# A change to a kernel

A Trainium2 kernel in raw Bass. Each change is traced through the code before it is run; then its result is given, and at the end why.

## The inputs

From the reference program:

~~~python
D_MODEL = 1024
BATCH = 1
SEQ = 256
DEPTH = 2
EXPAND = 2
D_INNER = EXPAND * D_MODEL
POOL_WINDOWS = (2, 4, 8, 16)
N_POOL_GROUPS = len(POOL_WINDOWS)
POOL_GROUP_DIM = D_INNER // N_POOL_GROUPS
HEAD_DIM = 128
N_HEADS = D_INNER // HEAD_DIM
MOBA_BLOCK = 256
MOBA_TOPK = 3
Q_CHUNK = 16
ROPE_THETA = 10000.0
EPS = 1e-6
N_MIXERS = 2
kernel_name = "hybrid_pool_moba_gated"
_drawn_inputs = setup_inputs
def setup_inputs(seed: int = 0) -> dict:
    key = jax.random.key(seed)
    ks = jax.random.split(key, 12)
    f32 = jnp.float32
    nrm = jax.random.normal
    x = nrm(ks[0], (BATCH, SEQ, D_MODEL), f32)
    norm0 = 1.0 + 0.02 * nrm(ks[1], (D_MODEL,), f32)
    w_in0 = nrm(ks[2], (D_MODEL, 2 * D_INNER), f32) * D_MODEL ** -0.5
    w_pool0 = nrm(ks[3], (N_POOL_GROUPS, POOL_GROUP_DIM, POOL_GROUP_DIM), f32) * POOL_GROUP_DIM ** -0.5
    pool_scale0 = 1.0 + 0.02 * nrm(ks[4], (D_INNER,), f32)
    w_out0 = nrm(ks[5], (D_INNER, D_MODEL), f32) * D_INNER ** -0.5
    norm1 = 1.0 + 0.02 * nrm(ks[6], (D_MODEL,), f32)
    w_in1 = nrm(ks[7], (D_MODEL, 4 * D_INNER), f32) * D_MODEL ** -0.5
    q_norm1 = 1.0 + 0.02 * nrm(ks[8], (HEAD_DIM,), f32)
    k_norm1 = 1.0 + 0.02 * nrm(ks[9], (HEAD_DIM,), f32)
    w_out1 = nrm(ks[10], (D_INNER, D_MODEL), f32) * D_INNER ** -0.5
    return {"x": x,
            "norm0": norm0, "w_in0": w_in0, "w_pool0": w_pool0,
            "pool_scale0": pool_scale0, "w_out0": w_out0,
            "norm1": norm1, "w_in1": w_in1, "q_norm1": q_norm1,
            "k_norm1": k_norm1, "w_out1": w_out1}
def setup_inputs(seed=0):
    import zlib
    import numpy as np
    out = dict(_drawn_inputs(seed))
    spreads = {}
    factors = {'norm0': 3.919, 'pool_scale0': 6.169, 'norm1': 8.0, 'q_norm1': 8.0, 'k_norm1': 8.0}
    for name, (base, spread) in spreads.items():
        noise = np.random.default_rng([zlib.crc32(name.encode()), seed]).standard_normal(out[name].shape)
        drawn = base * np.exp(spread * noise) if base else spread * noise
        out[name] = __import__('jax').numpy.asarray(drawn.astype(out[name].dtype))
    for name, factor in factors.items():
        out[name] = (out[name] * factor).astype(out[name].dtype)
    return out
~~~

## The kernel

This version passes the check below. Parts that the changes do not touch are left out, as marked.

~~~python
from contextlib import ExitStack
import numpy as np
import concourse.bass as bass
from concourse import mybir
F32 = mybir.dt.float32
F32R = mybir.dt.float32r
BF16 = mybir.dt.bfloat16
ALU = mybir.AluOpType
ACT = mybir.ActivationFunctionType
AX_X = mybir.AxisListType.X
P = 128
SEQ = 256
D_MODEL = 1024
D_INNER = 2048
HEAD_DIM = 128
POOL_WINDOWS = (2, 4, 8, 16)
ROPE_THETA = 10000.0
EPS = 1e-6
TT = SEQ // P
KD = D_MODEL // P
KI = D_INNER // P
COLS = 512
GK = 4
GROUPS = D_INNER // COLS
HPG = COLS // HEAD_DIM
RING = 4
EDGE = max(POOL_WINDOWS)
BAND = P + EDGE
MASKED = -1e30
N_POOL = 4 * GROUPS
N_OUT0 = N_POOL + GROUPS
N_L1 = N_OUT0 + 2 * (KI // GK)
N_OUT1 = N_L1 + 8 * GROUPS
N_END = N_OUT1 + 8
OUT1_ORDER = [(0, 0), (0, 1), (0, 2), (1, 0), (1, 1), (1, 2), (0, 3), (1, 3)]
C_POOL = 0
C_EDGE = C_POOL + GROUPS * BAND
C_COS = C_EDGE + GROUPS * EDGE
C_SIN = C_COS + TT * HEAD_DIM
C_MASK = C_SIN + TT * HEAD_DIM
C_END = C_MASK + P
def constant_tables():
    s, t = np.arange(P)[:, None], np.arange(BAND)[None, :]
    pool = np.zeros((P, GROUPS, BAND), np.float32)
    edge = np.zeros((P, GROUPS, EDGE), np.float32)
    for g, w in enumerate(POOL_WINDOWS):
        inside = ((t - s >= 0) & (t - s < w)).astype(np.float32)
        own = (t == s).astype(np.float32)
        pool[:, g] = inside / np.float32(w) - own
        count = np.minimum(np.arange(EDGE) + 1, w).astype(np.float32)
        edge[:, g] = inside[:, :EDGE] / count - own[:, :EDGE]
    inv = np.float32(ROPE_THETA) ** (-np.arange(0, HEAD_DIM, 2, dtype=np.float32) / np.float32(HEAD_DIM))
    ang = np.arange(SEQ, dtype=np.float32)[:, None] * inv[None, :].astype(np.float32)
    cos, sin = np.cos(ang), np.sin(ang)
    cos2 = np.concatenate([cos, cos], 1).reshape(TT, P, HEAD_DIM).transpose(1, 0, 2)
    sin2 = np.concatenate([-sin, sin], 1).reshape(TT, P, HEAD_DIM).transpose(1, 0, 2)
    mask = np.where(np.arange(P)[None, :] <= np.arange(P)[:, None], 0.0, MASKED)
    parts = [pool, edge, cos2, sin2, mask]
    table = np.concatenate([a.reshape(P, -1) for a in parts], 1).astype(np.float32)
    assert table.shape[1] == C_END
    return table, np.eye(P, dtype=np.float32)
class Chain:
    def __init__(self, eng, sem):
        self.eng, self.sem, self.base, self.made = eng, sem, 0, 0
    def mark(self, ins):
        ins.then_inc(self.sem, 1)
        self.made += 1
        return self.base + self.made
    def wait(self, value):
        self.eng.wait_ge(self.sem, value)
    def done(self, ins):
        self.wait(self.mark(ins))
    def rebase(self, base):
        self.base, self.made = base, 0
def bass_hybrid_trunk(nc, x, norm0, w_in0, w_pool0, pool_scale0, w_out0, norm1, w_in1,
                      q_norm1, k_norm1, w_out1, table, eye, out):
    with ExitStack() as ctx:
        def sb(name, shape, dt=F32):
            return ctx.enter_context(nc.sbuf_tensor(name, shape, dt))
        def sem(name):
            return ctx.enter_context(nc.semaphore(name))
        raw = sb("raw", [P, RING, GK * COLS])
        w_hi = sb("w_hi", [P, RING, GK * COLS], F32R)
        w_lo = sb("w_lo", [P, RING, GK * COLS], F32R)
        xs = sb("xs", [P, TT, D_MODEL])
        hT_hi = sb("hT_hi", [P, KD, SEQ], F32R)
        hT_lo = sb("hT_lo", [P, KD, SEQ], F32R)
        aT_hi = sb("aT_hi", [P, KI, SEQ], F32R)
        aT_lo = sb("aT_lo", [P, KI, SEQ], F32R)
        wide = sb("wide", [P, TT, D_INNER])
        u_hi = sb("u_hi", [P, TT, COLS], F32R)
        u_lo = sb("u_lo", [P, TT, COLS], F32R)
        band = sb("band", [P, GROUPS, BAND], F32R)
        edge_hi = sb("edge_hi", [P, GROUPS, EDGE], F32R)
        edge_lo = sb("edge_lo", [P, GROUPS, EDGE], F32R)
        ysb = sb("ysb", [P, 2, TT, COLS])
        k_s = sb("k_s", [P, TT, COLS])
        qT = sb("qT", [P, HPG, SEQ])
# ... lines 99 to 105 left out
        vec_rows = qT[0:32, 0, 0:P]
# ... lines 107 to 115 left out
        qk_mean = sb("qk_mean", [P, 2, TT, HPG])
# ... lines 117 to 119 left out
        row_sum = sb("row_sum", [P, HPG, TT])
        row_inv = sb("row_inv", [P, HPG, TT])
        o_scale = sb("o_scale", [P, HPG, TT])
        gate1 = wide[:, :, 0:COLS]
        scratch = [wide[:, :, COLS:2 * COLS], wide[:, :, 2 * COLS:3 * COLS]]
        qk = [wide[:, :, 3 * COLS:4 * COLS], k_s[:, :, :]]
        y1 = ysb[:, 0]
        v_s = ysb[:, 1]
        staged = wide[:, :, :].rearrange("p t n -> p (t n)")
        gain_q = staged[:, C_END:C_END + HEAD_DIM]
        gain_k = staged[:, C_END + HEAD_DIM:C_END + 2 * HEAD_DIM]
        acc = [[ctx.enter_context(nc.psum_tensor(f"acc{b}{t}", [P, COLS], F32)) for t in range(TT)] for b in range(2)]
        aux = [ctx.enter_context(nc.psum_tensor(f"aux{i}", [P, COLS], F32)) for i in range(4)]
        raw_landed = [sem(f"raw_landed{i}") for i in range(RING)]
        eye_landed, gains_landed, table_landed = sem("eye_landed"), sem("gains_landed"), sem("table_landed")
        x_landed = [sem(f"x_landed{t}") for t in range(TT)]
        hi_first = sem("hi_first")
        hi_made = sem("hi_made")
        w_split = sem("w_split")
        w_used = sem("w_used")
        tile0_ready = sem("tile0_ready")
        gains_turned, gains_made = sem("gains_turned"), sem("gains_made")
        tables_made, poolmat_made = sem("tables_made"), sem("poolmat_made")
        sumsq_made, rstd_made = sem("sumsq_made"), sem("rstd_made")
        h_turned, h_hi, h_split = sem("h_turned"), sem("h_hi"), sem("h_split")
        u_hi_made, u_split = sem("u_hi_made"), sem("u_split")
        pooled, pooled_hi, pooled_split = sem("pooled"), sem("pooled_hi"), sem("pooled_split")
        tanh_made, gate_made = sem("tanh_made"), sem("gate_made")
        y0_made = sem("y0_made")
        y_turned, y_hi, y_split = sem("y_turned"), sem("y_hi"), sem("y_split")
        x1_made = sem("x1_made")
        qkv_out = [sem("q_out"), sem("k_out"), sem("v_out")]
# ... lines 152 to 158 left out
        scores_ready, bias_made, exp_made = sem("scores_ready"), sem("bias_made"), sem("exp_made")
        p_turned, pT_made, o_ready, y1_made = sem("p_turned"), sem("pT_made"), sem("o_ready"), sem("y1_made")
        out_made, out_stored = sem("out_made"), sem("out_stored")
        dve_chain, pool_chain, act_chain = sem("dve_chain"), sem("pool_chain"), sem("act_chain")
        block = ctx.enter_context(nc.Block())
        def product_ready(eng, t, i, n):
            if t == 0:
                eng.wait_ge(tile0_ready, i + 1)
            else:
                eng.wait_ge(w_used, n + 1)
        w_in0_v = w_in0.rearrange("(k p) n -> p k n", p=P)
# ... lines 170 to 173 left out
        def _(sp):
            def load(slot, src, n=None):
                if n is not None:
                    sp.wait_ge(w_split, n - RING + 1)
                sp.dma_start(raw[:, slot, :].rearrange("p (k n) -> p k n", k=GK), src).then_inc(raw_landed[slot], 16)
            def load_in0(g, first=False):
                for j in range(4):
                    src = w_in0_v[:, (j % 2) * GK:(j % 2 + 1) * GK, bass.ds((j // 2) * D_INNER + g * COLS, COLS)]
                    load(j, src, None if first else 4 * g + j)
            load_in0(0, first=True)
            with sp.Fori(1, GROUPS) as g:
                load_in0(g)
            for g in range(GROUPS):
                load(g, w_pool0[g].rearrange("(k p) n -> p k n", p=P), N_POOL + g)
            for h in range(2):
                for q in range(4):
                    load(q, w_out0_v[:, q * GK:(q + 1) * GK, h * COLS:(h + 1) * COLS], N_OUT0 + 4 * h + q)
            with sp.Fori(0, GROUPS) as g:
                for j in range(8):
                    src = w_in1_v[:, (j % 2) * GK:(j % 2 + 1) * GK, bass.ds((j // 2) * D_INNER + g * COLS, COLS)]
                    load(j % RING, src, N_L1 + 8 * g + j)
            for i, (h, q) in enumerate(OUT1_ORDER):
                load(i % RING, w_out1_v[:, q * GK:(q + 1) * GK, h * COLS:(h + 1) * COLS], N_OUT1 + i)
            for i in range(2 * TT):
                h, t = i // TT, i % TT
                sp.wait_ge(out_made, i + 1)
                sp.dma_start(out[0, t * P:(t + 1) * P, h * COLS:(h + 1) * COLS],
                             ysb[:, h, t, :]).then_inc(out_stored, 16)
            sp.wait_ge(out_stored, 16 * 2 * TT)
        @block.gpsimd
        def _(pool):
            chain = Chain(pool, pool_chain)
            chain.done(pool.memset(minus_half[:, :], -0.5))
            chain.done(pool.memset(head_eps[:, :, :], HEAD_DIM * EPS))
            chain.done(pool.memset(head_root[:, :, :], HEAD_DIM ** 0.5))
            for n in range(RING - 1):
                pool.wait_ge(raw_landed[n], 16)
                pool.tensor_scalar(w_hi[:, n, :], raw[:, n, :], 1.0, 1.0, ALU.mult, ALU.mult).then_inc(hi_first, 1)
            def row_norm(times):
                pool.wait_ge(sumsq_made, 2 * TT * times)
                chain.done(pool.tensor_tensor(mean[:, :], sumsq[:, :, 0], sumsq[:, :, 1], ALU.add))
                chain.done(pool.tensor_scalar(mean[:, :], mean[:, :], 1.0 / D_MODEL, EPS, ALU.mult, ALU.add))
                chain.done(pool.tensor_tensor(rstd[:, :], mean[:, :], minus_half[:, 0:TT], ALU.pow))
                pool.tensor_scalar(rstd_half[:, :], rstd[:, :], 0.5, 1.0, ALU.mult, ALU.mult).then_inc(rstd_made, 1)
            row_norm(1)
            pool.wait_ge(table_landed, 3 * 16)
            chain.done(pool.tensor_scalar(band[:, :, :].rearrange("p g n -> p (g n)"), staged[:, C_POOL:C_EDGE],
                                          1.0, 1.0, ALU.mult, ALU.mult))
            chain.done(pool.tensor_scalar(edge_hi[:, :, :].rearrange("p g n -> p (g n)"), staged[:, C_EDGE:C_COS],
                                          1.0, 1.0, ALU.mult, ALU.mult))
            pool.tensor_tensor(edge_lo[:, :, :].rearrange("p g n -> p (g n)"), staged[:, C_EDGE:C_COS],
                               edge_hi[:, :, :].bitcast(F32).rearrange("p g n -> p (g n)"),
                               ALU.subtract).then_inc(poolmat_made, 1)
            pool.tensor_copy(mask_b[:, :], staged[:, C_MASK:C_END])
            pool.wait_ge(eye_landed, 16)
            pool.tensor_copy(ident_b[:, :], ident[:, :])
            half = HEAD_DIM // 2
            for i, gain in enumerate((gain_q, gain_k)):
                for t in range(TT):
# ... lines 233 to 236 left out
                    last = pool.tensor_tensor(rope_tab[:, 2 * i + 1, t, half:], sin[:, half:], gain[:, 0:half],
                                              ALU.mult)
            last.then_inc(tables_made, 1)
            row_norm(2)
            def norm_rope(g, i, first=False):
                v = qk[i]
                pool.wait_ge(qkv_out[i], TT * (g + 1))
                pool.tensor_tensor(scratch[i], v, v, ALU.mult).then_inc(squared[i], 1)
                pool.wait_ge(summed[i], g + 1)
                chain.done(pool.tensor_tensor(qk_mean[:, i], qk_sum[:, i], head_eps[:, :, :], ALU.add))
                if i == 0 and not first:
                    pool.wait_ge(exp_made, HPG * g)
                scaled = pool.tensor_tensor(qk_rstd[:, i], qk_mean[:, i],
                                            minus_half[:, :].rearrange("p (t h) -> p t h", t=TT), ALU.pow)
# ... lines 251 to 280 left out
        @block.scalar
        def _(act):
            act.dma_start(ident[:, :], eye).then_inc(eye_landed, 16)
            act.dma_start(vec_rows[0:KD, :], norm0.rearrange("(k p) -> k p", p=P)).then_inc(gains_landed, 16)
            act.dma_start(vec_rows[KD:2 * KD, :], norm1.rearrange("(k p) -> k p", p=P)).then_inc(gains_landed, 16)
            act.dma_start(vec_rows[2 * KD:, :], pool_scale0.rearrange("(k p) -> k p", p=P)).then_inc(gains_landed, 16)
            for t in range(TT):
                act.dma_start(xs[:, t, :], x[0, t * P:(t + 1) * P, :]).then_inc(x_landed[t], 16)
            act.dma_start(staged[:, 0:C_END], table).then_inc(table_landed, 16)
            act.dma_start(gain_q, q_norm1.partition_broadcast(P)).then_inc(table_landed, 16)
            act.dma_start(gain_k, k_norm1.partition_broadcast(P)).then_inc(table_landed, 16)
            def weight_hi(n, slot, landed):
                act.wait_ge(raw_landed[slot], landed)
                act.wait_ge(w_used, n - RING + 1)
                act.activation(w_hi[:, slot, :], raw[:, slot, :], ACT.Copy).then_inc(hi_made, 1)
            def static_hi(n):
                weight_hi(n, n % RING, 16 * (n // RING + 1))
            def turned_hi(dst, f0, bank, turned, made, gain=None):
                act.wait_ge(turned[0], turned[1])
                if gain is None:
                    act.activation(dst[:, bass.ds(f0, 2), :].rearrange("p f s -> p (f s)"), aux[bank][:, :],
                                   ACT.Copy).then_inc(made, 1)
                    return
                for j in range(2):
                    ins = act.activation(dst[:, f0 + j, :], aux[bank][:, j * SEQ:(j + 1) * SEQ], ACT.Copy,
                                         scale=gains[:, gain + f0 + j:gain + f0 + j + 1])
                ins.then_inc(made, 1)
            def squares(t, half):
                act.activation(ysb[:, half, t], xs[:, t, half * COLS:(half + 1) * COLS], ACT.Square,
                               accum_out=sumsq[:, t, half:half + 1]).then_inc(sumsq_made, 1)
            act.wait_ge(gains_turned, 1)
            act.activation(gains[:, :], aux[3][:, 0:2 * KD + KI], ACT.Copy).then_inc(gains_made, 1)
            act.wait_ge(gains_made, 1)
            for b in range(KD // 2):
                turned_hi(hT_hi, 2 * b, b, (h_turned, b + 1), h_hi, gain=0)
            for t in range(TT):
                for half in range(2):
                    squares(t, half)
            act.wait_ge(raw_landed[3], 16)
            act.activation(w_hi[:, 3, :], raw[:, 3, :], ACT.Copy).then_inc(hi_made, 1)
            with act.Fori(0, GROUPS) as g:
                weight_hi(4 * g + 4, 0, 16 * (g + 2))
                act.wait_ge(rstd_made, 1)
                for t in range(TT):
                    product_ready(act, t, 2 * g, 4 * g + 1)
                    act.activation(u_hi[:, t, :], acc[0][t][:, :], ACT.Copy,
                                   scale=rstd[:, t:t + 1]).then_inc(u_hi_made, 1)
                weight_hi(4 * g + 5, 1, 16 * (g + 2))
                for b in range(2):
                    turned_hi(aT_hi, HPG * g + 2 * b, b, (pooled, 2 * g + b + 1), pooled_hi)
                weight_hi(4 * g + 6, 2, 16 * (g + 2))
                act.wait_ge(poolmat_made, 1)
                act.wait_ge(tables_made, 1)
                for t in range(TT):
                    product_ready(act, t, 2 * g + 1, 4 * g + 3)
# ... lines 336 to 338 left out
            def y0_hi(g):
                for b in range(2):
                    turned_hi(aT_hi, HPG * g + 2 * b, 2 * (g % 2) + b, (y_turned, 2 * g + b + 1), y_hi, gain=2 * KD)
# ... lines 342 to 368 left out
            def probs_out(g, h):
                act.wait_ge(p_turned, HPG * g + h + 1)
                if h > 0:
                    act.wait_ge(o_ready, HPG * g + h)
                act.activation(probsT[:, :], aux[2][:, 0:3 * P], ACT.Copy).then_inc(pT_made, 1)
            def qkv_evacuate(g, which, first=False):
                if first:
                    pass
                elif which < 2:
                    act.wait_ge(qk_turned[which], 2 * g)
                else:
                    act.wait_ge(o_ready, HPG * g)
                dst = (*qk, v_s)[which]
                for t in range(TT):
                    product_ready(act, t, 14 + 4 * g + which, N_L1 + 8 * g + 2 * which + 1)
                    ins = act.activation(dst[:, t, :], acc[which % 2][t][:, :], ACT.Copy, scale=rstd[:, t:t + 1])
                    ins.then_inc(qkv_out[which], 1)
            def qkT_out(g, i):
                for b in range(2):
                    act.wait_ge(qk_turned[i], 2 * g + b + 1)
                    dst = (qT, kT)[i]
                    act.activation(dst[:, 2 * b:2 * b + 2, :].rearrange("p h s -> p (h s)"), aux[2 * i + b][:, :],
                                   ACT.Copy).then_inc(qkT_made[i], 1)
            def tanh_z(g, first):
                for t in range(TT):
                    product_ready(act, t, 17 + 4 * g, N_L1 + 8 * g + 7)
                    if not first:
                        act.wait_ge(y1_made, HPG * g)
                    act.activation(gate1[:, t, :], acc[1][t][:, :], ACT.Tanh,
                                   scale=rstd_half[:, t:t + 1]).then_inc(tanh_made, 1)
# ... lines 399 to 401 left out
            def layer1(g, attend):
                def w(j):
                    weight_hi(N_L1 + 3 + 8 * g + j, (N_L1 + 3 + j) % RING, 16 * ((N_L1 + 3 + j) // RING + 1) + 32 * g)
# ... lines 405 to 423 left out
                    probs_out(g - 1, 3)
                w(5)
                qkv_evacuate(g, 2, not attend)
                qkT_out(g, 0)
                w(6)
                w(7)
                tanh_z(g, not attend)
                if attend:
# ... lines 432 to 448 left out
        def _(pe):
            def granule(n, slot, buf, free, src_hi, src_lo, k0, first, last, need=None, mid=None):
                if first and free:
                    pe.wait_ge(*free)
                pe.wait_ge(w_split, n + 1)
                order = [(t, k) for t in range(TT) for k in range(GK)] if last and not mid and not need else \
                    [(t, k) for k in range(GK) for t in range(TT)]
                for i, (t, k) in enumerate(order):
                    if mid and i == 2 * TT:
                        mid()
                    if need and t == 0:
                        need(k0 + k)
                    whi = w_hi[:, slot, k * COLS:(k + 1) * COLS]
                    wlo = w_lo[:, slot, k * COLS:(k + 1) * COLS]
                    shi = src_hi[:, k0 + k, t * P:(t + 1) * P]
                    slo = src_lo[:, k0 + k, t * P:(t + 1) * P]
                    a = acc[buf][t][:, :]
                    pe.matmul(a, shi, whi, start=first and k == 0, stop=False)
                    pe.matmul(a, shi, wlo, start=False, stop=False)
                    ins = pe.matmul(a, slo, whi, start=False, stop=last and k == GK - 1)
                    if last and k == GK - 1 and t == 0:
                        ins.then_inc(tile0_ready, 1)
                    if i == TT * GK - 1:
                        ins.then_inc(w_used, 1)
            def turn(dst_banks, src, made):
                for f in range(HPG):
                    for t in range(TT):
                        c = (f % 2) * SEQ + t * P
                        ins = pe.transpose(aux[dst_banks[f // 2]][:, c:c + P], src[:, t, f * P:(f + 1) * P],
                                           ident[:, :])
                    if f % 2:
                        ins.then_inc(made, 1)
            pe.wait_ge(eye_landed, 16)
            pe.wait_ge(gains_landed, 3 * 16)
            pe.transpose(aux[3][:, 0:32], vec_rows, ident[0:32, 0:32]).then_inc(gains_turned, 1)
            for t in range(TT):
                pe.wait_ge(x_landed[t], 16)
            turn((0, 1), xs[:, :, 0:COLS], h_turned)
            pe.wait_ge(gains_made, 1)
            turn((2, 3), xs[:, :, COLS:], h_turned)
            def h_needed(base):
                def need(k):
                    if k % 2 == 0:
                        pe.wait_ge(h_split, base + k // 2 + 1)
                return need
            def pool_tokens(g):
                pe.wait_ge(poolmat_made, 1)
                pe.wait_ge(u_split, TT * (g + 1))
                for f in range(HPG):
                    bank, c = aux[f // 2], (f % 2) * SEQ
                    for t in range(TT):
                        for part in (u_hi, u_lo):
                            lhs = part[:, t, f * P:(f + 1) * P]
                            if t == 0:
                                pe.matmul(bank[:, c:c + EDGE], lhs, edge_hi[:, g, :], start=part is u_hi, stop=False,
                                          skip_group_check=True)
                                pe.matmul(bank[:, c:c + EDGE], lhs, edge_lo[:, g, :], start=False, stop=False,
                                          skip_group_check=True)
                                pe.matmul(bank[:, c + EDGE:c + BAND], lhs, band[:, g, EDGE:BAND], start=False,
                                          stop=False, skip_group_check=True)
                            else:
                                ins = pe.matmul(bank[:, c + P:c + 2 * P], lhs, band[:, g, 0:P], start=False,
                                                stop=True, skip_group_check=True)
                    if f % 2:
                        ins.then_inc(pooled, 1)
            with pe.Fori(0, GROUPS) as g:
                for j in range(4):
                    granule(4 * g + j, j, j // 2, None, hT_hi, hT_lo, GK * (j % 2), first=j % 2 == 0, last=j % 2 == 1,
                            need=h_needed(0) if j < 2 else None)
                    if j == 2:
                        pool_tokens(g)
            def turn_y0(g):
                pe.wait_ge(y0_made, g + 1)
                if g >= 2:
                    pe.wait_ge(y_split, 2 * (g - 1))
                turn((2 * (g % 2), 2 * (g % 2) + 1), ysb[:, g % 2], y_turned)
            pe.wait_ge(pooled_split, 2 * GROUPS)
# ... lines 526 to 530 left out
            def turn_x1(half):
                pe.wait_ge(x1_made, TT * (half + 1))
                turn((2 * half, 2 * half + 1), xs[:, :, half * COLS:(half + 1) * COLS], h_turned)
            for half in range(2):
                for q in range(4):
                    pe.wait_ge(y_split, 2 * (q + 1))
                    granule(N_OUT0 + 4 * half + q, q, half, (y0_made, 3 + half), aT_hi, aT_lo, GK * q, first=q == 0, last=q == 3)
                    if (half, q) == (0, 0):
                        turn_y0(GROUPS - 1)
                    if (half, q) == (1, 0):
                        turn_x1(0)
            pe.wait_ge(tables_made, 1)
            def scores(g, h):
                for i in range(2):
# ... lines 545 to 572 left out
            def turn_qk(g, i, first):
                pe.wait_ge(roped[i], g + 1)
                if first:
                    pass
                elif i == 0:
                    pe.wait_ge(exp_made, HPG * g)
                else:
                    pe.wait_ge(y1_made, HPG * g)
                turn((2 * i, 2 * i + 1), qk[i], qk_turned[i])
            def turn_y1(g, after_q):
                pe.wait_ge(y1_made, HPG * (g + 1))
                if after_q is not None:
                    pe.wait_ge(qkT_made[0], 2 * (after_q + 1))
                turn((0, 1), y1, y_turned)
            def attend(g, j):
                if j < HPG:
                    scores(g, j)
                if 2 <= j < HPG + 2:
                    values(g, j - 2)
                if 1 <= j < HPG + 1:
                    turn_probs(g, j - 1)
            def layer1(g, first):
                for j in range(8):
                    which = j // 2
                    free = {0: (x1_made, TT) if first else (qkv_out[2], TT * g),
                            1: (x1_made, 2 * TT) if first else (gate_made, TT * (GROUPS + g)),
                            2: (qkv_out[0], TT * (g + 1)), 3: (qkv_out[1], TT * (g + 1))}[which]
                    granule(N_L1 + 8 * g + j, j % RING, which % 2, free, hT_hi, hT_lo,
                            GK * (j % 2), first=j % 2 == 0, last=j % 2 == 1,
                            need=h_needed(4) if first and j < 2 else None,
                            mid=(lambda: turn_x1(1)) if first and j == 0 else None)
                    if not first:
                        attend(g - 1, j)
                    if j == 5:
                        turn_qk(g, 0, first)
                    if j == 7:
                        if not first:
                            turn_y1(g - 1, g)
                        turn_qk(g, 1, first)
            layer1(0, first=True)
            with pe.Fori(1, GROUPS) as g:
                layer1(g, first=False)
            last = GROUPS - 1
            for j, (half, q) in enumerate(OUT1_ORDER):
                pe.wait_ge(y_split, 8 + 2 * (q + 1))
                granule(N_OUT1 + j, j % RING, half, ((qkv_out[2], TT * GROUPS), (gate_made, 2 * TT * GROUPS))[half], aT_hi, aT_lo, GK * q, first=q == 0, last=q == 3)
                attend(last, j)
                if j == 5:
                    turn_y1(last, None)
        @block.vector
        def _(dve):
            chain = Chain(dve, dve_chain)
            def weight_lo(n, slot):
                dve.wait_ge(hi_made, n - RING + 2)
                dve.tensor_tensor(w_lo[:, slot, :], raw[:, slot, :], w_hi[:, slot, :].bitcast(F32),
                                  ALU.subtract).then_inc(w_split, 1)
            def turned_lo(dst, hi_src, f0, bank, hi_sem, hi_count, made, gain=None):
                dve.wait_ge(hi_sem, hi_count)
                if gain is None:
                    dve.tensor_tensor(dst[:, bass.ds(f0, 2), :].rearrange("p f s -> p (f s)"), aux[bank][:, :],
                                      hi_src[:, bass.ds(f0, 2), :].bitcast(F32).rearrange("p f s -> p (f s)"),
                                      ALU.subtract).then_inc(made, 1)
                    return
                for j in range(2):
                    ins = dve.scalar_tensor_tensor(dst[:, f0 + j, :], aux[bank][:, j * SEQ:(j + 1) * SEQ],
                                                   gains[:, gain + f0 + j:gain + f0 + j + 1],
                                                   hi_src[:, f0 + j, :].bitcast(F32), ALU.mult, ALU.subtract)
                ins.then_inc(made, 1)
            def first_lo(n):
                dve.wait_ge(hi_first, n + 1)
                dve.tensor_tensor(w_lo[:, n, :], raw[:, n, :], w_hi[:, n, :].bitcast(F32),
                                  ALU.subtract).then_inc(w_split, 1)
            for b in range(2):
                turned_lo(hT_lo, hT_hi, 2 * b, b, h_hi, b + 1, h_split, gain=0)
            first_lo(0)
            for b in range(2, 4):
                turned_lo(hT_lo, hT_hi, 2 * b, b, h_hi, b + 1, h_split, gain=0)
            first_lo(1)
            first_lo(2)
            weight_lo(3, 3)
            with dve.Fori(0, GROUPS) as g:
                weight_lo(4 * g + 4, 0)
# ... lines 655 to 663 left out
                for t in range(TT):
                    dve.wait_ge(tanh_made, TT * g + t + 1)
                    gate = wide[:, t, bass.ds(g * COLS, COLS)]
                    ins = dve.scalar_tensor_tensor(gate, gate, 1.0, acc[1][t][:, :], ALU.add, ALU.mult)
                    ins.then_inc(gate_made, 1)
                weight_lo(4 * g + 6, 2)
                weight_lo(4 * g + 7, 3)
            def y0_lo(g):
                for b in range(2):
                    turned_lo(aT_lo, aT_hi, HPG * g + 2 * b, 2 * (g % 2) + b, y_hi, 2 * g + b + 1, y_split,
                              gain=2 * KD)
            dve.wait_ge(gate_made, TT * GROUPS)
            for g in range(GROUPS):
                n = N_POOL + 3 + g
# ... lines 678 to 745 left out
                def w(j):
                    weight_lo(N_L1 + 3 + 8 * g + j, (N_L1 + 3 + j) % RING)
# ... lines 748 to 785 left out
            last = GROUPS - 1
            dve.wait_ge(gate_made, TT * 2 * GROUPS)
            for j in range(6):
                if j < HPG:
# ... lines 790 to 796 left out
            for half in range(2):
                for t in range(TT):
                    product_ready(dve, t, 30 + half, N_OUT1 + 6 + half)
                    dve.wait_ge(y_turned, 16)
                    dve.tensor_tensor(ysb[:, half, t, :], acc[half][t][:, :], xs[:, t, half * COLS:(half + 1) * COLS],
                                      ALU.add).then_inc(out_made, 1)
_INS = ["x", "norm0", "w_in0", "w_pool0", "pool_scale0", "w_out0", "norm1", "w_in1", "q_norm1", "k_norm1", "w_out1"]
def kernel(**inputs):
    import concourse.bacc as _bacc
    from concourse import mybir as _mybir
    from concourse.bass_utils import run_bass_kernel_spmd as _run
    nc = _bacc.Bacc("TRN2", target_bir_lowering=False, num_devices=1)
    arrays, args = {}, []
    table, eye = constant_tables()
    for name, a in [(n, np.ascontiguousarray(inputs[n])) for n in _INS] + [("table", table), ("eye", eye)]:
        arrays[f"in_{name}_dram"] = a
        args.append(nc.dram_tensor(f"in_{name}_dram", a.shape, _mybir.dt.from_np(a.dtype), kind="ExternalInput").ap())
    args.append(nc.dram_tensor("out_0_dram", (1, SEQ, D_MODEL), F32, kind="ExternalOutput").ap())
    bass_hybrid_trunk(nc, *args)
    r = _run(nc, [arrays], core_ids=[0])
    return r.results[0]["out_0_dram"]
~~~

## The check

Each version is built for the chip and then run in the instruction-level simulator with its race detector on. The run must end, and the outputs must be finite and agree with the reference within bounds. A version can fail by a data race, a semaphore race, a deadlock, NaN or inf, wrong values, a read of memory that it has not written, or a refusal by the build. The simulator fills memory that was never written with NaN and refuses most reads of bytes that still belong to an earlier tile.

## Change 1, to the kernel above

~~~diff
--- before.py
+++ after.py
@@ -26,6 +26,7 @@
 RING = 4
 EDGE = max(POOL_WINDOWS)
 BAND = P + EDGE
+POOL_COLS = BAND + 2 * EDGE
 MASKED = -1e30
 N_POOL = 4 * GROUPS
 N_OUT0 = N_POOL + GROUPS
@@ -33,32 +34,29 @@
 N_OUT1 = N_L1 + 8 * GROUPS
 N_END = N_OUT1 + 8
 OUT1_ORDER = [(0, 0), (0, 1), (0, 2), (1, 0), (1, 1), (1, 2), (0, 3), (1, 3)]
-C_POOL = 0
-C_EDGE = C_POOL + GROUPS * BAND
-C_COS = C_EDGE + GROUPS * EDGE
+C_COS = 0
 C_SIN = C_COS + TT * HEAD_DIM
 C_MASK = C_SIN + TT * HEAD_DIM
 C_END = C_MASK + P
 def constant_tables():
     s, t = np.arange(P)[:, None], np.arange(BAND)[None, :]
-    pool = np.zeros((P, GROUPS, BAND), np.float32)
-    edge = np.zeros((P, GROUPS, EDGE), np.float32)
+    pool = np.zeros((P, GROUPS, POOL_COLS), np.float32)
     for g, w in enumerate(POOL_WINDOWS):
         inside = ((t - s >= 0) & (t - s < w)).astype(np.float32)
         own = (t == s).astype(np.float32)
-        pool[:, g] = inside / np.float32(w) - own
+        pool[:, g, :BAND] = inside / np.float32(w) - own
         count = np.minimum(np.arange(EDGE) + 1, w).astype(np.float32)
-        edge[:, g] = inside[:, :EDGE] / count - own[:, :EDGE]
+        pool[:, g, BAND:BAND + EDGE] = inside[:, :EDGE] / count - own[:, :EDGE]
     inv = np.float32(ROPE_THETA) ** (-np.arange(0, HEAD_DIM, 2, dtype=np.float32) / np.float32(HEAD_DIM))
     ang = np.arange(SEQ, dtype=np.float32)[:, None] * inv[None, :].astype(np.float32)
     cos, sin = np.cos(ang), np.sin(ang)
     cos2 = np.concatenate([cos, cos], 1).reshape(TT, P, HEAD_DIM).transpose(1, 0, 2)
     sin2 = np.concatenate([-sin, sin], 1).reshape(TT, P, HEAD_DIM).transpose(1, 0, 2)
     mask = np.where(np.arange(P)[None, :] <= np.arange(P)[:, None], 0.0, MASKED)
-    parts = [pool, edge, cos2, sin2, mask]
+    parts = [cos2, sin2, mask]
     table = np.concatenate([a.reshape(P, -1) for a in parts], 1).astype(np.float32)
     assert table.shape[1] == C_END
-    return table, np.eye(P, dtype=np.float32)
+    return table, pool.reshape(P, -1), np.eye(P, dtype=np.float32)
 class Chain:
     def __init__(self, eng, sem):
         self.eng, self.sem, self.base, self.made = eng, sem, 0, 0
@@ -72,8 +70,7 @@
         self.wait(self.mark(ins))
     def rebase(self, base):
         self.base, self.made = base, 0
-def bass_hybrid_trunk(nc, x, norm0, w_in0, w_pool0, pool_scale0, w_out0, norm1, w_in1,
-                      q_norm1, k_norm1, w_out1, table, eye, out):
+def bass_hybrid_trunk(nc, x, w_in0, w_pool0, w_out0, w_in1, w_out1, gain_rows, qk_gains, table, pool_table, eye, out):
     with ExitStack() as ctx:
         def sb(name, shape, dt=F32):
             return ctx.enter_context(nc.sbuf_tensor(name, shape, dt))
@@ -90,9 +87,8 @@
         wide = sb("wide", [P, TT, D_INNER])
         u_hi = sb("u_hi", [P, TT, COLS], F32R)
         u_lo = sb("u_lo", [P, TT, COLS], F32R)
-        band = sb("band", [P, GROUPS, BAND], F32R)
+        pool_mat = sb("pool_mat", [P, POOL_COLS], F32R)
         edge_hi = sb("edge_hi", [P, GROUPS, EDGE], F32R)
-        edge_lo = sb("edge_lo", [P, GROUPS, EDGE], F32R)
         ysb = sb("ysb", [P, 2, TT, COLS])
         k_s = sb("k_s", [P, TT, COLS])
         qT = sb("qT", [P, HPG, SEQ])
@@ -120,6 +116,8 @@
         row_sum = sb("row_sum", [P, HPG, TT])
         row_inv = sb("row_inv", [P, HPG, TT])
         o_scale = sb("o_scale", [P, HPG, TT])
+        pool_mats = k_s[:, :, :].rearrange("p t n -> p (t n)")[:, 0:GROUPS * POOL_COLS].rearrange(
+            "p (g n) -> p g n", g=GROUPS)
         gate1 = wide[:, :, 0:COLS]
         scratch = [wide[:, :, COLS:2 * COLS], wide[:, :, 2 * COLS:3 * COLS]]
         qk = [wide[:, :, 3 * COLS:4 * COLS], k_s[:, :, :]]
@@ -132,14 +130,16 @@
         aux = [ctx.enter_context(nc.psum_tensor(f"aux{i}", [P, COLS], F32)) for i in range(4)]
         raw_landed = [sem(f"raw_landed{i}") for i in range(RING)]
         eye_landed, gains_landed, table_landed = sem("eye_landed"), sem("gains_landed"), sem("table_landed")
-        x_landed = [sem(f"x_landed{t}") for t in range(TT)]
+        x_landed = [sem(f"x_landed{h}") for h in range(2)]
+        piece_landed = [sem(f"piece_landed{i}") for i in range(GK - 1)]
+        piece_hi, piece_split = sem("piece_hi"), sem("piece_split")
         hi_first = sem("hi_first")
         hi_made = sem("hi_made")
         w_split = sem("w_split")
         w_used = sem("w_used")
         tile0_ready = sem("tile0_ready")
         gains_turned, gains_made = sem("gains_turned"), sem("gains_made")
-        tables_made, poolmat_made = sem("tables_made"), sem("poolmat_made")
+        tables_made, poolmat_made, poolmat_placed = sem("tables_made"), sem("poolmat_made"), sem("poolmat_placed")
         sumsq_made, rstd_made = sem("sumsq_made"), sem("rstd_made")
         h_turned, h_hi, h_split = sem("h_turned"), sem("h_hi"), sem("h_split")
         u_hi_made, u_split = sem("u_hi_made"), sem("u_split")
@@ -177,9 +177,15 @@
                     sp.wait_ge(w_split, n - RING + 1)
                 sp.dma_start(raw[:, slot, :].rearrange("p (k n) -> p k n", k=GK), src).then_inc(raw_landed[slot], 16)
             def load_in0(g, first=False):
-                for j in range(4):
+                for j in range(1 if first else 0, 4):
                     src = w_in0_v[:, (j % 2) * GK:(j % 2 + 1) * GK, bass.ds((j // 2) * D_INNER + g * COLS, COLS)]
                     load(j, src, None if first else 4 * g + j)
+            for half in range(2):
+                c = slice(half * COLS, (half + 1) * COLS)
+                sp.dma_start(xs[:, :, c], x[0].rearrange("(t p) n -> p t n", p=P)[:, :, c]).then_inc(x_landed[half], 16)
+            for k in range(GK):
+                sp.dma_start(raw[:, 0, k * COLS:(k + 1) * COLS],
+                             w_in0_v[:, k, 0:COLS]).then_inc((*piece_landed, raw_landed[0])[k], 16)
             load_in0(0, first=True)
             with sp.Fori(1, GROUPS) as g:
                 load_in0(g)
@@ -206,7 +212,12 @@
             chain.done(pool.memset(minus_half[:, :], -0.5))
             chain.done(pool.memset(head_eps[:, :, :], HEAD_DIM * EPS))
             chain.done(pool.memset(head_root[:, :, :], HEAD_DIM ** 0.5))
-            for n in range(RING - 1):
+            for k in range(GK):
+                piece = slice(k * COLS, (k + 1) * COLS)
+                pool.wait_ge((*piece_landed, raw_landed[0])[k], 16)
+                pool.tensor_scalar(w_hi[:, 0, piece], raw[:, 0, piece], 1.0, 1.0, ALU.mult,
+                                   ALU.mult).then_inc(piece_hi, 1)
+            for n in range(1, RING - 1):
                 pool.wait_ge(raw_landed[n], 16)
                 pool.tensor_scalar(w_hi[:, n, :], raw[:, n, :], 1.0, 1.0, ALU.mult, ALU.mult).then_inc(hi_first, 1)
             def row_norm(times):
@@ -217,12 +228,9 @@
                 pool.tensor_scalar(rstd_half[:, :], rstd[:, :], 0.5, 1.0, ALU.mult, ALU.mult).then_inc(rstd_made, 1)
             row_norm(1)
             pool.wait_ge(table_landed, 3 * 16)
-            chain.done(pool.tensor_scalar(band[:, :, :].rearrange("p g n -> p (g n)"), staged[:, C_POOL:C_EDGE],
-                                          1.0, 1.0, ALU.mult, ALU.mult))
-            chain.done(pool.tensor_scalar(edge_hi[:, :, :].rearrange("p g n -> p (g n)"), staged[:, C_EDGE:C_COS],
-                                          1.0, 1.0, ALU.mult, ALU.mult))
-            pool.tensor_tensor(edge_lo[:, :, :].rearrange("p g n -> p (g n)"), staged[:, C_EDGE:C_COS],
-                               edge_hi[:, :, :].bitcast(F32).rearrange("p g n -> p (g n)"),
+            edge = pool_mats[:, :, BAND:BAND + EDGE]
+            chain.done(pool.tensor_scalar(edge_hi[:, :, :], edge, 1.0, 1.0, ALU.mult, ALU.mult))
+            pool.tensor_tensor(pool_mats[:, :, BAND + EDGE:], edge, edge_hi[:, :, :].bitcast(F32),
                                ALU.subtract).then_inc(poolmat_made, 1)
             pool.tensor_copy(mask_b[:, :], staged[:, C_MASK:C_END])
             pool.wait_ge(eye_landed, 16)
@@ -281,14 +289,12 @@
         @block.scalar
         def _(act):
             act.dma_start(ident[:, :], eye).then_inc(eye_landed, 16)
-            act.dma_start(vec_rows[0:KD, :], norm0.rearrange("(k p) -> k p", p=P)).then_inc(gains_landed, 16)
-            act.dma_start(vec_rows[KD:2 * KD, :], norm1.rearrange("(k p) -> k p", p=P)).then_inc(gains_landed, 16)
-            act.dma_start(vec_rows[2 * KD:, :], pool_scale0.rearrange("(k p) -> k p", p=P)).then_inc(gains_landed, 16)
-            for t in range(TT):
-                act.dma_start(xs[:, t, :], x[0, t * P:(t + 1) * P, :]).then_inc(x_landed[t], 16)
+            act.dma_start(vec_rows, gain_rows).then_inc(gains_landed, 16)
+            act.wait_ge(x_landed[0], 16)
+            act.dma_start(pool_mats.rearrange("p g n -> p (g n)"), pool_table).then_inc(table_landed, 16)
             act.dma_start(staged[:, 0:C_END], table).then_inc(table_landed, 16)
-            act.dma_start(gain_q, q_norm1.partition_broadcast(P)).then_inc(table_landed, 16)
-            act.dma_start(gain_k, k_norm1.partition_broadcast(P)).then_inc(table_landed, 16)
+            act.dma_start(staged[:, C_END:C_END + 2 * HEAD_DIM],
+                          qk_gains.partition_broadcast(P)).then_inc(table_landed, 16)
             def weight_hi(n, slot, landed):
                 act.wait_ge(raw_landed[slot], landed)
                 act.wait_ge(w_used, n - RING + 1)
@@ -313,6 +319,7 @@
             act.wait_ge(gains_made, 1)
             for b in range(KD // 2):
                 turned_hi(hT_hi, 2 * b, b, (h_turned, b + 1), h_hi, gain=0)
+            act.wait_ge(x_landed[1], 16)
             for t in range(TT):
                 for half in range(2):
                     squares(t, half)
@@ -321,6 +328,9 @@
             with act.Fori(0, GROUPS) as g:
                 weight_hi(4 * g + 4, 0, 16 * (g + 2))
                 act.wait_ge(rstd_made, 1)
+                act.wait_ge(poolmat_made, 1)
+                product_ready(act, 0, 2 * g, 4 * g + 1)
+                act.activation(pool_mat[:, :], pool_mats[:, g, :], ACT.Copy).then_inc(poolmat_placed, 1)
                 for t in range(TT):
                     product_ready(act, t, 2 * g, 4 * g + 1)
                     act.activation(u_hi[:, t, :], acc[0][t][:, :], ACT.Copy,
@@ -329,7 +339,6 @@
                 for b in range(2):
                     turned_hi(aT_hi, HPG * g + 2 * b, b, (pooled, 2 * g + b + 1), pooled_hi)
                 weight_hi(4 * g + 6, 2, 16 * (g + 2))
-                act.wait_ge(poolmat_made, 1)
                 act.wait_ge(tables_made, 1)
                 for t in range(TT):
                     product_ready(act, t, 2 * g + 1, 4 * g + 3)
@@ -424,8 +433,8 @@
                     probs_out(g - 1, 3)
                 w(5)
                 qkv_evacuate(g, 2, not attend)
+                w(6)
                 qkT_out(g, 0)
-                w(6)
                 w(7)
                 tanh_z(g, not attend)
                 if attend:
@@ -450,7 +459,8 @@
             def granule(n, slot, buf, free, src_hi, src_lo, k0, first, last, need=None, mid=None):
                 if first and free:
                     pe.wait_ge(*free)
-                pe.wait_ge(w_split, n + 1)
+                if not (isinstance(n, int) and n == 0):
+                    pe.wait_ge(w_split, n + 1)
                 order = [(t, k) for t in range(TT) for k in range(GK)] if last and not mid and not need else \
                     [(t, k) for k in range(GK) for t in range(TT)]
                 for i, (t, k) in enumerate(order):
@@ -458,6 +468,8 @@
                         mid()
                     if need and t == 0:
                         need(k0 + k)
+                    if isinstance(n, int) and n == 0 and t == 0:
+                        pe.wait_ge(*((piece_split, k + 1) if k < GK - 1 else (w_split, 1)))
                     whi = w_hi[:, slot, k * COLS:(k + 1) * COLS]
                     wlo = w_lo[:, slot, k * COLS:(k + 1) * COLS]
                     shi = src_hi[:, k0 + k, t * P:(t + 1) * P]
@@ -470,8 +482,8 @@
                         ins.then_inc(tile0_ready, 1)
                     if i == TT * GK - 1:
                         ins.then_inc(w_used, 1)
-            def turn(dst_banks, src, made):
-                for f in range(HPG):
+            def turn(dst_banks, src, made, tiles=range(HPG)):
+                for f in tiles:
                     for t in range(TT):
                         c = (f % 2) * SEQ + t * P
                         ins = pe.transpose(aux[dst_banks[f // 2]][:, c:c + P], src[:, t, f * P:(f + 1) * P],
@@ -479,20 +491,21 @@
                     if f % 2:
                         ins.then_inc(made, 1)
             pe.wait_ge(eye_landed, 16)
-            pe.wait_ge(gains_landed, 3 * 16)
+            pe.wait_ge(gains_landed, 16)
             pe.transpose(aux[3][:, 0:32], vec_rows, ident[0:32, 0:32]).then_inc(gains_turned, 1)
-            for t in range(TT):
-                pe.wait_ge(x_landed[t], 16)
+            pe.wait_ge(x_landed[0], 16)
             turn((0, 1), xs[:, :, 0:COLS], h_turned)
-            pe.wait_ge(gains_made, 1)
-            turn((2, 3), xs[:, :, COLS:], h_turned)
+            def turn_x_rest():
+                pe.wait_ge(x_landed[1], 16)
+                pe.wait_ge(gains_made, 1)
+                turn((2, 3), xs[:, :, COLS:], h_turned)
             def h_needed(base):
                 def need(k):
                     if k % 2 == 0:
                         pe.wait_ge(h_split, base + k // 2 + 1)
                 return need
             def pool_tokens(g):
-                pe.wait_ge(poolmat_made, 1)
+                pe.wait_ge(poolmat_placed, g + 1)
                 pe.wait_ge(u_split, TT * (g + 1))
                 for f in range(HPG):
                     bank, c = aux[f // 2], (f % 2) * SEQ
@@ -500,23 +513,27 @@
                         for part in (u_hi, u_lo):
                             lhs = part[:, t, f * P:(f + 1) * P]
                             if t == 0:
-                                pe.matmul(bank[:, c:c + EDGE], lhs, edge_hi[:, g, :], start=part is u_hi, stop=False,
+                                pe.matmul(bank[:, c:c + EDGE], lhs, pool_mat[:, BAND:BAND + EDGE], start=part is u_hi, stop=False,
                                           skip_group_check=True)
-                                pe.matmul(bank[:, c:c + EDGE], lhs, edge_lo[:, g, :], start=False, stop=False,
+                                pe.matmul(bank[:, c:c + EDGE], lhs, pool_mat[:, BAND + EDGE:], start=False, stop=False,
                                           skip_group_check=True)
-                                pe.matmul(bank[:, c + EDGE:c + BAND], lhs, band[:, g, EDGE:BAND], start=False,
+                                pe.matmul(bank[:, c + EDGE:c + BAND], lhs, pool_mat[:, EDGE:BAND], start=False,
                                           stop=False, skip_group_check=True)
                             else:
-                                ins = pe.matmul(bank[:, c + P:c + 2 * P], lhs, band[:, g, 0:P], start=False,
+                                ins = pe.matmul(bank[:, c + P:c + 2 * P], lhs, pool_mat[:, 0:P], start=False,
                                                 stop=True, skip_group_check=True)
                     if f % 2:
                         ins.then_inc(pooled, 1)
-            with pe.Fori(0, GROUPS) as g:
+            def layer0(g, first):
                 for j in range(4):
                     granule(4 * g + j, j, j // 2, None, hT_hi, hT_lo, GK * (j % 2), first=j % 2 == 0, last=j % 2 == 1,
-                            need=h_needed(0) if j < 2 else None)
+                            need=h_needed(0) if first and j < 2 else None,
+                            mid=turn_x_rest if first and j == 0 else None)
                     if j == 2:
                         pool_tokens(g)
+            layer0(0, first=True)
+            with pe.Fori(1, GROUPS) as g:
+                layer0(g, first=False)
             def turn_y0(g):
                 pe.wait_ge(y0_made, g + 1)
                 if g >= 2:
@@ -603,7 +620,7 @@
                             mid=(lambda: turn_x1(1)) if first and j == 0 else None)
                     if not first:
                         attend(g - 1, j)
-                    if j == 5:
+                    if j == 6:
                         turn_qk(g, 0, first)
                     if j == 7:
                         if not first:
@@ -613,12 +630,20 @@
             with pe.Fori(1, GROUPS) as g:
                 layer1(g, first=False)
             last = GROUPS - 1
+            def turn_y1_last(b):
+                pe.wait_ge(y1_made, HPG * last + 2 * b + 2)
+                pe.wait_ge(exp_made, HPG * last + 3 + b)
+                turn((0, 1), y1, y_turned, tiles=(2 * b, 2 * b + 1))
+            def y_needed(k):
+                if k % 2 == 0:
+                    pe.wait_ge(y_split, 8 + k // 2 + 1)
             for j, (half, q) in enumerate(OUT1_ORDER):
-                pe.wait_ge(y_split, 8 + 2 * (q + 1))
-                granule(N_OUT1 + j, j % RING, half, ((qkv_out[2], TT * GROUPS), (gate_made, 2 * TT * GROUPS))[half], aT_hi, aT_lo, GK * q, first=q == 0, last=q == 3)
+                granule(N_OUT1 + j, j % RING, half, ((qkv_out[2], TT * GROUPS), (gate_made, 2 * TT * GROUPS))[half],
+                        aT_hi, aT_lo, GK * q, first=q == 0, last=q == 3, need=y_needed if j < 7 else None,
+                        mid=(lambda: turn_y1_last(1)) if j == 6 else None)
                 attend(last, j)
-                if j == 5:
-                    turn_y1(last, None)
+                if j == 4:
+                    turn_y1_last(0)
         @block.vector
         def _(dve):
             chain = Chain(dve, dve_chain)
@@ -639,15 +664,25 @@
                                                    hi_src[:, f0 + j, :].bitcast(F32), ALU.mult, ALU.subtract)
                 ins.then_inc(made, 1)
             def first_lo(n):
-                dve.wait_ge(hi_first, n + 1)
+                dve.wait_ge(hi_first, n)
                 dve.tensor_tensor(w_lo[:, n, :], raw[:, n, :], w_hi[:, n, :].bitcast(F32),
                                   ALU.subtract).then_inc(w_split, 1)
-            for b in range(2):
+            def piece_lo(k):
+                piece = slice(k * COLS, (k + 1) * COLS)
+                dve.wait_ge(piece_hi, k + 1)
+                dve.tensor_tensor(w_lo[:, 0, piece], raw[:, 0, piece], w_hi[:, 0, piece].bitcast(F32),
+                                  ALU.subtract).then_inc(piece_split if k < GK - 1 else w_split, 1)
+            def h0_lo(b):
                 turned_lo(hT_lo, hT_hi, 2 * b, b, h_hi, b + 1, h_split, gain=0)
-            first_lo(0)
-            for b in range(2, 4):
-                turned_lo(hT_lo, hT_hi, 2 * b, b, h_hi, b + 1, h_split, gain=0)
+            h0_lo(0)
+            piece_lo(0)
+            piece_lo(1)
+            h0_lo(1)
+            piece_lo(2)
+            piece_lo(3)
+            h0_lo(2)
             first_lo(1)
+            h0_lo(3)
             first_lo(2)
             weight_lo(3, 3)
             with dve.Fori(0, GROUPS) as g:
@@ -800,15 +835,20 @@
                     dve.wait_ge(y_turned, 16)
                     dve.tensor_tensor(ysb[:, half, t, :], acc[half][t][:, :], xs[:, t, half * COLS:(half + 1) * COLS],
                                       ALU.add).then_inc(out_made, 1)
-_INS = ["x", "norm0", "w_in0", "w_pool0", "pool_scale0", "w_out0", "norm1", "w_in1", "q_norm1", "k_norm1", "w_out1"]
+_INS = ["x", "w_in0", "w_pool0", "w_out0", "w_in1", "w_out1"]
 def kernel(**inputs):
     import concourse.bacc as _bacc
     from concourse import mybir as _mybir
     from concourse.bass_utils import run_bass_kernel_spmd as _run
     nc = _bacc.Bacc("TRN2", target_bir_lowering=False, num_devices=1)
     arrays, args = {}, []
-    table, eye = constant_tables()
-    for name, a in [(n, np.ascontiguousarray(inputs[n])) for n in _INS] + [("table", table), ("eye", eye)]:
+    table, pool_table, eye = constant_tables()
+    gain_rows = np.concatenate([np.asarray(inputs[n]) for n in ("norm0", "norm1", "pool_scale0")]).reshape(-1, P)
+    qk_gains = np.concatenate([np.asarray(inputs[n]) for n in ("q_norm1", "k_norm1")])
+    laid_out = [(n, np.ascontiguousarray(inputs[n])) for n in _INS]
+    laid_out += [("gain_rows", gain_rows), ("qk_gains", qk_gains), ("table", table), ("pool_table", pool_table),
+                 ("eye", eye)]
+    for name, a in laid_out:
         arrays[f"in_{name}_dram"] = a
         args.append(nc.dram_tensor(f"in_{name}_dram", a.shape, _mybir.dt.from_np(a.dtype), kind="ExternalInput").ap())
     args.append(nc.dram_tensor("out_0_dram", (1, SEQ, D_MODEL), F32, kind="ExternalOutput").ap())
~~~

### Trace

1. Hunks in order.
 - Constants: POOL_COLS = 144 + 32 = 176; C_COS = 0, C_END = 256 + 256 + 128 = 640; a separate [128, 704] pool_table.
 - Arguments: gain_rows and qk_gains replace five vectors.
 - SBUF: `band` and `edge_lo` go; `pool_mat` [P, 176] F32R comes; `pool_mats` is a view of `k_s`.
 - Semaphores: x_landed per column half, piece_landed x3, piece_hi, piece_split, poolmat_placed.
 - SP: loads x and slot 0 in four pieces.
 - Pool: slot 0 by pieces; edges computed inside pool_mats.
 - ACT: merged DMAs, a wait on x_landed[1], one pool_mat copy per g, w(6) before qkT_out(g, 0).
 - PE: piece waits in granule 0, turn_x_rest in the middle of it, layer0(0) peeled, turn_qk(g, 0) at j == 6, last y1 turn in halves, y_needed.
 - DVE: piece_lo, h0_lo, first_lo waits on n.
 - Host: new array list.

2. Host order against signature. args come as x, w_in0, w_pool0, w_out0, w_in1, w_out1, gain_rows, qk_gains, table, pool_table, eye, out; the signature lists the same order. gain_rows has 8 + 8 + 16 = 32 rows of 128, matching vec_rows and the `gain=0` and `gain=2 * KD` columns.

3. Does every table byte have a writer before its read? table_landed gets three DMAs: pool_table into k_s columns 0..703 (k_s has 1024), table into staged 0..639, and qk_gains into 640..895, which is gain_q then gain_k. Pool waits for 3 * 16, the full sum. Each piece of slot 0 has its own semaphore; piece 3 puts raw_landed[0] at 16, and the next load makes 32, as `16 * (g + 2)` asks at g = 0. x_landed[0] and [1] each carry one DMA. The Trainium skill's DMA page warns that partial increments of a shared semaphore prove nothing; here only full totals are awaited.

4. Is k_s free while it holds the matrices? Pool writes the lo edges and increments poolmat_made; ACT waits for that before `pool_mats[:, g, :]`. The next printed writer is qkv_evacuate with which = 1, on ACT itself, after all four copies, and only behind layer 1 products. The new Pool operands are SBUF views of shape [P, 4, 16]; no PSUM is involved.

5. Does the single pool_mat get overwritten under the matmuls? At g = 1 ACT waits tile0_ready >= 3, raised by granule 5 on PE. pool_tokens(0) was issued after granule 2, ahead of granules 3, 4 and 5, and the skill's TensorE page states that matmuls start and finish in program order. At g = 3 the value is 7, from granule 13, behind pool_tokens(2). In the other direction PE waits poolmat_placed >= g + 1. Widths: c..c+16 takes columns 144..159 and 160..175; c+16..c+144 takes 16..143, which is 128; c+128..c+256 takes 0..127. The F32R copy rounds the same edge that Pool rounded into edge_hi, so the lo part still fits it.

6. Start-up: can PE, ACT, DVE and Pool wait in a circle? PE turns half 0 (h_turned 2). ACT makes h_hi 1 and 2, then waits for h_turned 3. Pool makes piece_hi 1..4 from DMAs alone. DVE: h0_lo(0) gives h_split 1, pieces 0 and 1 give piece_split 2. PE runs k = 0 and 1, then at i == 4 turns half 1, needing x_landed[1] and gains_made, both reachable. DVE h0_lo(1) gives h_split 2, piece 2 gives 3, piece 3 gives w_split 1. Then k = 2 wants h_split 2 and piece_split 3, and k = 3 wants w_split 1. Granule 1 needs h_split 3 and 4 plus w_split 2; DVE reaches h0_lo(2), first_lo(1), h0_lo(3). hi_first is now 1 for slot 1 and 2 for slot 2, matching `dve.wait_ge(hi_first, n)`. ACT then reaches squares, and row_norm(1) has its four increments. No circle.

7. Does w_split 1 still free raw slot 0 for load 4? Piece_lo(3) raises it, the last of four pieces on the in-order DVE, each behind its Pool read through piece_hi. w_hi slot 0 is rewritten by ACT only after w_used >= 1.

8. Is losing h_needed for g >= 1 safe? The peeled granule 1 waited for h_split 4, and hT is unchanged through layer 0. Granule 4g + 1 now runs t first: tile0_ready follows tile 0's k = 3, and ACT reads acc[0][0] while PE writes acc[0][1], another bank. Reuse of acc[0] stays behind u_split >= 2(g + 1) in pool_tokens(g). aux[0] and aux[1] at pool_tokens(0) are behind h_split 4, so both readers finished. For g >= 1 the DVE order between pooled_split and u_split is left out; the diff does not alter it.

9. The aux[3] gains are read by ACT before gains_made; turn_x_rest waits on it. Transposes in the middle of granule 0 hit aux[2] and aux[3], while the open groups are in acc[0][0] and acc[0][1], so no zero region is shared.

10. Layer 1 swap: does ACT's w(6) ahead of qkT_out block? It waits w_used >= N_L1 + 8g + 6, meaning granules j = 0..5, and a raw load that needs w_split N_L1 + 8g + 6, made by w(2). PE then needs w(3) for granule 6, already issued, and turns q after it. ACT takes qkT_out, then w(7) needs granule 6, which is finished. Granule 7 needs w(4). turn_y1 at j == 7 waits for qkT_made[0] >= 2(g + 1), which follows the turn at j == 6. The chain closes for g = 0, 1 and 3.

11. Last stage. y_needed: k = 0 wants 9, k = 10 wants 14, k = 12 wants 15, k = 14 wants 16. The half-turn after j == 4 needs y1_made 14 and exp_made 15; values(1) went out at j = 3 and scores(3) at j = 3. It raises y_turned to 15 into aux[0]. values(3) goes at j = 5, so y1_made 16 can come. Granule 6 needs y_split 15 first, then turns tiles 2 and 3 into aux[1] behind exp_made 16, raising y_turned to 16, then wants y_split 16. This holds if y1_hi and y1_lo take the halves separately; those bodies are left out, as are the banks of scores and values. The waits 3 + b fit alternating banks.

12. Could the output overwrite y1 too early? DVE waits `y_turned, 16` before ysb[:, 0]. The first half-turn reads columns 0..255 while DVE may write heads 2 and 3 at 256..511, so they are disjoint. Granule 6 still ends tile 0 with tile0_ready 31, and granule 7 has y_split 16 already awaited.

13. Pool chain: one `chain.done` fewer before the loops. Values come from `self.base + self.made`; the rebase calls are left out, so nothing printed fixes an old count. SBUF shrinks: 2304 + 256 bytes leave and 704 arrive.

14. Weighing: no printed line gives a fault. The riskiest access is the single pool_mat rewrite, closed by `product_ready(act, 0, 2 * g, 4 * g + 1)`. What remains open is the unseen y1_hi/y1_lo order against the split turn. The forecast is a pass.

Verdict before the run: it passes the check (chance of passing: 82 in 100).

### Result

The version passed the check.

## Why change 1 passed

A near version was refused by the build:

~~~text
AssertionError: ran out of SBUF while allocating tensor qk_mean (dt.float32[128, 2, 2, 4]); need 64B, have 0B (base=229344, top=229344)
  line 858, in kernel: bass_hybrid_trunk(nc, *args)
  line 115, in bass_hybrid_trunk: qk_mean = sb("qk_mean", [P, 2, TT, HPG])
  line 79, in sb: return ctx.enter_context(nc.sbuf_tensor(name, shape, dt))
~~~

From that version to this one (the hunks that bear on the fault; 6 others are left out):

~~~diff
--- before.py
+++ after.py
@@ -91,6 +88,6 @@
         u_hi = sb("u_hi", [P, TT, COLS], F32R)
         u_lo = sb("u_lo", [P, TT, COLS], F32R)
-        pool_mats = sb("pool_mats", [P, GROUPS, POOL_COLS], F32R)
         pool_mat = sb("pool_mat", [P, POOL_COLS], F32R)
+        edge_hi = sb("edge_hi", [P, GROUPS, EDGE], F32R)
         ysb = sb("ysb", [P, 2, TT, COLS])
         k_s = sb("k_s", [P, TT, COLS])
@@ -120,4 +117,6 @@
         row_inv = sb("row_inv", [P, HPG, TT])
         o_scale = sb("o_scale", [P, HPG, TT])
+        pool_mats = k_s[:, :, :].rearrange("p t n -> p (t n)")[:, 0:GROUPS * POOL_COLS].rearrange(
+            "p (g n) -> p g n", g=GROUPS)
         gate1 = wide[:, :, 0:COLS]
         scratch = [wide[:, :, COLS:2 * COLS], wide[:, :, 2 * COLS:3 * COLS]]
@@ -229,12 +228,8 @@
                 pool.tensor_scalar(rstd_half[:, :], rstd[:, :], 0.5, 1.0, ALU.mult, ALU.mult).then_inc(rstd_made, 1)
             row_norm(1)
-            pool.wait_ge(table_landed, 2 * 16)
-            edge_hi = pool_mats[:, :, BAND:BAND + EDGE]
-            edge = staged[:, C_EDGE:C_COS].rearrange("p (g n) -> p g n", g=GROUPS)
-            chain.done(pool.tensor_scalar(pool_mats[:, :, 0:BAND],
-                                          staged[:, C_POOL:C_EDGE].rearrange("p (g n) -> p g n", g=GROUPS),
-                                          1.0, 1.0, ALU.mult, ALU.mult))
-            chain.done(pool.tensor_scalar(edge_hi, edge, 1.0, 1.0, ALU.mult, ALU.mult))
-            pool.tensor_tensor(pool_mats[:, :, BAND + EDGE:], edge, edge_hi.bitcast(F32),
+            pool.wait_ge(table_landed, 3 * 16)
+            edge = pool_mats[:, :, BAND:BAND + EDGE]
+            chain.done(pool.tensor_scalar(edge_hi[:, :, :], edge, 1.0, 1.0, ALU.mult, ALU.mult))
+            pool.tensor_tensor(pool_mats[:, :, BAND + EDGE:], edge, edge_hi[:, :, :].bitcast(F32),
                                ALU.subtract).then_inc(poolmat_made, 1)
             pool.tensor_copy(mask_b[:, :], staged[:, C_MASK:C_END])
@@ -297,4 +292,5 @@
             act.dma_start(vec_rows, gain_rows).then_inc(gains_landed, 16)
             act.wait_ge(x_landed[0], 16)
+            act.dma_start(pool_mats.rearrange("p g n -> p (g n)"), pool_table).then_inc(table_landed, 16)
             act.dma_start(staged[:, 0:C_END], table).then_inc(table_landed, 16)
             act.dma_start(staged[:, C_END:C_END + 2 * HEAD_DIM],
~~~

The place where it could most easily have broken is SBUF space. The near version declared `pool_mats = sb("pool_mats", [P, GROUPS, POOL_COLS], F32R)`: 4 * 176 * 4 = 2816 bytes per partition, plus 704 for `pool_mat`, 3520 in all. The kernel before the change spent 2304 + 256 + 256 = 2816 on `band`, `edge_hi` and `edge_lo`, so the near version stood 704 higher. Its message stops at `qk_mean`: "need 64B, have 0B (base=229344, top=229344)".

The passing version declares only `pool_mat` (704) and `edge_hi` (256), 960 bytes: 2560 below the near version and 1856 below the kernel that already fitted. `pool_mats` is now a view of 704 of the 1024 floats of `k_s`.

The view is sound by lifetime. `pool_table` lands by DMA, Pool waits for `3 * 16`, and ACT copies behind `poolmat_made`. The next printed writer of `k_s` is `qkv_evacuate` with `which` 1, later on ACT, behind layer 1 products.

The deciding rule, that every `sb` tensor must fit below the top, comes from the message. The SBUF page puts about 208 KiB as usable after descriptor scratch, while the message's top is 229344; whether that address counts the scratch is not shown. A run on the chip: not run.

The trace in hindsight. Step 13 decided the space: 2304 + 256 leave and 704 arrive, a net fall of 1856 bytes, though it gave no total. Step 4 closed the price of that saving, the shared life of `k_s`. Recounts agree: table_landed 48, `tile0_ready` 3, 7 and 31, y_turned 14, 15 and 16, y_split 9 to 16. Steps 8, 10, 11 and 13 rested partly on left-out lines: the DVE order, the layer 1 bodies, the order of `y1_hi` and `y1_lo`, and the rebase calls. Step 5 assumed that ACT and Pool round to F32R alike. The pass settles these doubts for the simulator; the chip was not run.

To carry over. When a change adds a table to a kernel near the SBUF limit, add up the bytes of the declared tensors; a view such as `pool_mats` adds none. Where a table becomes a view of a later buffer, check that its last read comes before that buffer's first write.
